# A change to a kernel

A Trainium2 kernel in raw Bass. Each change is traced through the code before it is run; then its result is given, and at the end why.

## The inputs

From the reference program:

~~~python
D_MODEL = 1024
BATCH = 1
SEQ = 256
DEPTH = 1
HEAD_DIM = 64
SWA_Q_HEADS = 8
SWA_KV_HEADS = 2
SWA_GROUP = SWA_Q_HEADS // SWA_KV_HEADS
WINDOW = 128
FOX_HEADS = 4
MLA_HEADS = 4
MLA_Q_RANK = 256
MLA_KV_RANK = 128
MLA_NOPE_DIM = 64
MLA_ROPE_DIM = 32
MLA_V_DIM = 64
ROPE_THETA = 10000.0
REL_BUCKETS = 32
REL_MAX_DIST = 128
D_FF = 2816
CONV_WIDTH = 3
Q_BLOCK = 128
EPS = 1e-6
NEG_INF = -1e30
SWA_WIDTH = SWA_Q_HEADS * HEAD_DIM
FOX_WIDTH = FOX_HEADS * HEAD_DIM
MLA_WIDTH = MLA_HEADS * MLA_V_DIM
MIX_WIDTH = SWA_WIDTH + FOX_WIDTH + MLA_WIDTH
SWA_COLS = (SWA_Q_HEADS + 2 * SWA_KV_HEADS) * HEAD_DIM
FOX_COLS = 3 * FOX_HEADS * HEAD_DIM + FOX_HEADS
MLA_COLS = MLA_Q_RANK + MLA_KV_RANK + MLA_ROPE_DIM
IN_COLS = SWA_COLS + FOX_COLS + MLA_COLS
MLA_QK_DIM = MLA_NOPE_DIM + MLA_ROPE_DIM
DEPTH_2 = 2
N_SB_HEADS = 8
N_MOBA_HEADS = 8
N_ATT_HEADS = N_SB_HEADS + N_MOBA_HEADS
ATT_W = N_ATT_HEADS * HEAD_DIM
SB_QBLOCK = 128
MOBA_BLOCK = 256
MOBA_TOPK = 3
NEG = -1e30
def setup_inputs(seed=0):
    out = dict(first_inputs(seed))
    for name, value in second_inputs(seed + 1).items():
        if name != "x":
            out[name + "_2"] = value
    return out
def setup_inputs(seed=0):
    import zlib
    import numpy as np
    out = dict(_drawn_inputs(seed))
    spreads = {}
    factors = {'swa_sinks': 3.27, 'conv_b': 2.961, 'ret_gn_2': 4.108}
    for name, (base, spread) in spreads.items():
        noise = np.random.default_rng([zlib.crc32(name.encode()), seed]).standard_normal(out[name].shape)
        drawn = base * np.exp(spread * noise) if base else spread * noise
        out[name] = __import__('jax').numpy.asarray(drawn.astype(out[name].dtype))
    for name, factor in factors.items():
        out[name] = (out[name] * factor).astype(out[name].dtype)
    return out
~~~

## The kernel

This version passes the check below. Parts that the changes do not touch are left out, as marked.

~~~python
import math
from contextlib import ExitStack
import concourse.bass as bass
import numpy as np
from concourse import mybir
F32 = mybir.dt.float32
F32R = mybir.dt.float32r
ACT = mybir.ActivationFunctionType
ALU = mybir.AluOpType
P = 128
S = 256
D = 1024
DT = D // P
FF = 2816
FT = FF // P
# ... lines 16 to 18 left out
NEG = -1e30
HD = 64
# ... lines 21 to 25 left out
RAW_SLOTS, SPLIT_SLOTS = 4, 2
# ... lines 27 to 34 left out
LAT0, LAT1, KA, QA0, ROWS0, ROWS1, MLA, QA1, QF, KF = range(10)
# ... lines 36 to 39 left out
EARLY_MIXED = 6
# ... lines 41 to 45 left out
        self.name, self.n, self.kt, self.nb, self.per_unit = name, n, kt, nb, per_unit
# ... lines 47 to 67 left out
def lay_out_phases():
    out, chunk, unit = {}, 0, 0
    for name, n, kt, nb, per in PHASES:
        ph = out[name] = Phase(name, n, kt, nb, per, chunk, unit)
        chunk, unit = chunk + n, unit + ph.units
    return out
PH = lay_out_phases()
ORDER = list(PH.values())
CHUNKS = sum(ph.n for ph in ORDER)
def phase_of(chunk):
    for ph in ORDER:
# ... lines 79 to 86 stand in the diff
    for at, steps_, f in ADA_STEPS:
        if at == name:
            return n + sum(f(i) for i in range(c))
        n += sum(f(i) for i in range(steps_))
def ada_here(name, c):
    return ADA_AT[name](c) if name in ADA_AT else 0
COLS = {}
# ... lines 94 to 101 left out
ARENA = 17152
# ... lines 103 to 109 stand in the diff
RET = [("q", 2048), ("k", 2048), ("v", 4096)] + TAB3 + [("inner", 1536), ("t", 2048), ("sq", 1024), ("g", 2048), ("rb", S)]
TAB1_AT = sum(n for _, n in ATT1[:ATT1.index(TAB1[0])])
TAB2_AT = sum(n for _, n in ATT2[:ATT2.index(TAB2[0])])
TAB3_AT = sum(n for _, n in RET[:RET.index(TAB3[0])])
class Step:
    def __init__(self, j, i=None):
        self.j, self.i = j, i
    def n(self, f):
        if self.i is None:
            return f(self.j)
        by = f(self.j + UNROLL) - f(self.j)
        return self.i * by + f(self.j) if by else f(self.j)
# ... lines 122 to 135 left out
PRE, LATENT, GROUP, GROUP_F, POST, FFNPRE, FFNPOST, L0, L0F, L1, L1F, FINAL = range(12)
# ... lines 137 to 140 left out
def norm_tiles(norm):
    return sum(NORM_GROUPS[norm])
def scaled_before(norm):
    return sum(norm_tiles(i) for i in range(norm))
def tiles_before(norm):
    return sum(norm_tiles(i) for i in SPLITS if i < norm)
def x_before(norm):
    return sum(norm_tiles(i) for i in RESIDUALS if i < norm)
def groups_before(norm):
    return sum(len(NORM_GROUPS[i]) for i in range(norm))
def gathered_before(norm):
    return sum(additions(i, n) for i in range(norm) for n in NORM_GROUPS[i])
def additions(norm, n):
    if norm in (PRE, GROUP, FFNPRE, L0):
        return 0
    return max(n - 1 - 3, 0)
def group_of(norm, k):
    at = 0
    for g, n in enumerate(NORM_GROUPS[norm]):
        if k < at + n:
            return g
        at += n
# ... lines 163 to 173 stand in the diff
    with ctx:
        def sb(name, n, dt=F32, parts=P):
            return ctx.enter_context(nc.sbuf_tensor(name, [parts, n], dt))
        def sem(name):
            return ctx.enter_context(nc.semaphore(name))
# ... lines 179 to 182 left out
        hid_hi, hid_lo = sb("hid_hi", FT * S, F32R), sb("hid_lo", FT * S, F32R)
        x = sb("x", DT * S)
        cols = sb("cols", NCOLS)
        ident, ones = sb("ident", P), sb("ones", S)
# ... lines 187 to 192 left out
        head_stat = sb("head_stat", 3 * 16)
        ret_stat, v_sums = sb("ret_stat", 2 * 32), sb("v_sums", 24)
        arena = sb("arena", ARENA)
        cond_silu = arena[:, ADA0 - D:ADA0]
        ada_raw = [arena[:, ADA0 + i * CHUNK:ADA0 + (i + 1) * CHUNK] for i in range(2)]
        def parts(table, end=ADA0 - D):
# ... lines 199 to 204 left out
        e0, a1, ff, a2, rt = parts(EARLY), parts(ATT1), parts(FFN), parts(ATT2), parts(RET, ARENA)
        a2["e"], a2["pT"] = arena[:, ADA0:ADA0 + 3072], arena[:, ADA0 + 3072:ADA0 + 3840]
# ... lines 207 to 212 stand in the diff
            return cols[0:rows, o + j:o + j + n]
# ... lines 214 to 224 stand in the diff
        raw_in = [sem(f"raw_in{i}") for i in range(RAW_SLOTS)]
# ... lines 226 to 231 left out
        ada_sum, ada_out, cond_in, cond_ready = (sem(n) for n in ("ada_sum", "ada_out", "cond_in", "cond_ready"))
        ones_filled, band_ps, band_ready = sem("ones_filled"), sem("band_ps"), sem("band_ready")
        sq_ready, ssum_ready, pre_added = sem("sq_ready"), sem("ssum_ready"), sem("pre_added")
# ... lines 235 to 239 left out
        rot_ready, rot_done, f_in, f_ln, f_ready = (sem(n) for n in (
            "rot_ready", "rot_done", "f_in", "f_ln", "f_ready"))
        scores, scores_read, exps, probs, trans, trans_out, pv, att_out, o_hi, o_tiles = (sem(n) for n in (
            "scores", "scores_read", "exps", "probs", "trans", "trans_out", "pv", "att_out", "o_hi", "o_tiles"))
# ... lines 244 to 251 left out
        def units_done(eng, unit):
            for b in range(2):
                n = (unit + 1 - b) // 2
                if n > 0:
                    eng.wait_ge(lin_free[b], n)
# ... lines 257 to 259 left out
        def leave(ins, unit):
            return ins.then_inc(lin_free[unit % 2], 1)
        def v3(ap, n):
            return ap.rearrange("p (a b) -> p a b", a=n)
# ... lines 264 to 267 left out
        hh, hl = h_hi[:, :], h_lo[:, :]
# ... lines 269 to 275 stand in the diff
            POST: (e0["y"], e0["sq"], e0["y"], lambda k: col("post", k), None, None, None),
            FFNPRE: (x[:, :], e0["sq"], e0["y"], lambda k: col("ffnpre", k), no_shift, hh, hl),
# ... lines 278 to 301 left out
        heads1 = [swa_head(n) for n in range(4)] + [mla_head(n) for n in range(4)] + [swa_head(n) for n in range(4, 8)] \
# ... lines 303 to 305 left out
        for n in range(8, 16):
            heads2.append(dict(parts=[(half(a2["q"], n // 2, n % 2), half(a2["k"], n // 2, n % 2))],
                               bias=(mask2[:, 0:P], mask2[:, P:384]), sink=None,
# ... lines 309 to 311 left out
        def three_of(ap, n):
            return ap[:, n % 3 * 384:(n % 3 + 1) * 384]
        def head_stats(n):
# ... lines 315 to 320 stand in the diff
        AT_DECAY = {11 + h: h for h in range(RET_H)}
# ... lines 322 to 340 left out
        block = ctx.enter_context(nc.Block())
        @block.sync
        def _(sp):
# ... lines 344 to 349 left out
            def load_ada(step, f):
                slot = f(step.j) % 2
                if f(step.j) >= 2:
                    sp.wait_ge(ada_out, step.n(lambda c: f(c) - 1))
                sp.dma_start(ada_raw[slot], dram["ada"][bass.ds(step.n(lambda c: f(c) * P), P), :]).then_inc(ada_in[slot], 16)
            def weights_of(ph):
                def load(step):
# ... lines 357 to 360 left out
                    src = dram[ph.name][bass.ds(step.n(lambda c: c * P), P), 0:n]
                    sp.dma_start(raw[slot][:, 0:n], src).then_inc(raw_in[slot], 16)
                return load
            def phase(ph):
# ... lines 365 to 375 stand in the diff
                        load(Step(c))
                        for m in range(ada_here(ph.name, c - 2) if c >= 2 else 0):
# ... lines 378 to 380 left out
            for ph in ORDER:
                if ph.name == "up":
                    sp.wait_ge(h_tiles, tiles_before(FFNPRE))
# ... lines 384 to 389 stand in the diff
                sp.wait_ge(x_tiles, x_before(FINAL) + k + DT // 2)
                cut = slice(k * S, (k + DT // 2) * S)
# ... lines 392 to 394 left out
        def _(pool):
# ... lines 396 to 428 left out
                        nc.gpsimd.tensor_tensor(rt["sq"][:, 0:512], rt["sq"][:, 0:512], rt["sq"][:, 512:1024], ALU.add)\
                            .then_inc(ret_added, 1)
                if i == FFNPRE:
                    steps(pool, PH["up"].n, 2, 1, hidden)
        @block.scalar
        def _(act):
            chain = [0]
            def link(ins):
                chain[0] += 1
                ins.then_inc(act_chain, 1)
                act.wait_ge(act_chain, chain[0])
# ... lines 440 to 478 left out
            nc.scalar.activation(busy[:, :], ones[:, :], ACT.Copy).then_inc(busy_ready, 1)
# ... lines 480 to 484 left out
            nc.scalar.activation(band, tra[0][0:8, 0:BAND], ACT.Copy).then_inc(band_ready, 1)
            warm_root(PRE)
# ... lines 487 to 492 stand in the diff
                act.wait_ge(scores_read, base + n + 1)
                if sink is not None:
                    nc.scalar.activation(hs[:, 6:8], hs[:, 2:4], ACT.Exp, bias=sink)
# ... lines 496 to 516 stand in the diff
                leave(nc.scalar.activation(to, bank[:, 0:to.shape[1]], ACT.Copy, scale=scale), UNIT_OF[c])
            qscale, mla_scale = HD ** -0.5, (HD + ROPE) ** -0.5
# ... lines 519 to 531 left out
            nc.scalar.activation(warm[:, LATENT:LATENT + 1], ones[:, 0:1], ACT.Exp)
# ... lines 533 to 553 stand in the diff
                else:
                    act.wait_ge(half_done, 2 * (MLA + 1))
# ... lines 556 to 558 left out
            hi(QA1, ahead=0)
# ... lines 560 to 605 stand in the diff
            hi(out0 + 3)
            hi(out0 + 4)
            def copy_units(ph, norm):
                per = ph.per_unit
                def leave_unit(step):
# ... lines 611 to 615 left out
                    nc.scalar.activation(NORM[norm][1][:, cut], bank, ACT.Square).then_inc(sq_ready, w // S)
# ... lines 617 to 640 left out
            hi(SPLIT_AHEAD[FFNPRE], ahead=1)
# ... lines 642 to 649 stand in the diff
                return cols[:, bass.ds(v, 1)]
# ... lines 651 to 872 left out
        def _(pe):
# ... lines 874 to 938 left out
            def keep_busy(n, bank=tra[1]):
                for _ in range(n):
                    nc.tensor.matmul(bank[:, 0:S], busy[:, 0:P], busy[:, :], start=True, stop=True)
            def sums(i, wait=0, bank=tra[1]):
                sq, k0, added = NORM[i][1], 0, gathered_before(i)
                keep_busy(wait, bank)
                for g, n in enumerate(NORM_GROUPS[i]):
# ... lines 946 to 948 left out
                    if i == PRE:
# ... lines 950 to 956 stand in the diff
                            ins = nc.tensor.matmul(sums_bank(i)[:, 2 * g + r:2 * g + r + 1], sq[:, k * S + r * P:k * S + r * P + P], ones[:, 0:1],
                                                   start=k == 0 and r == 0, stop=k0 + n == norm_tiles(i) and k == todo[-1] and r == 1,
                                                   skip_group_check=True)
                    k0 += n
                ins.then_inc(ssum_ready, 1)
# ... lines 962 to 968 left out
            def norm(i, wait=8, chain=14, tiles=8, bank=tra[1]):
                sums(i, wait, bank)
# ... lines 971 to 978 stand in the diff
            pe.wait_ge(onehot_in, 16)
            nc.tensor.matmul(tra[0][0:8, 0:BAND], col("rel", 0, 8, BUCKETS + 1), onehot, start=True, stop=True).then_inc(band_ps, 1)
            pe.wait_ge(ones_filled, 1)
            norm(PRE, 0, 8, 4)
            def score_head(n, base, head):
                out = sco[n % 2]
                if n >= 2:
                    pe.wait_ge(scores_read, base + n - 1)
                first, todo = True, []
                for q, k in head["parts"]:
                    todo.append((out[:, 0:P], q[:, 0:P], k[:, 0:P]))
                    todo.append((out[:, P:384], q[:, P:S], k))
                for m, (o, q, k) in enumerate(todo):
                    ins = nc.tensor.matmul(o, q, k, start=first, stop=m == len(todo) - 1, skip_group_check=True)
                    first = False
                ins.then_inc(scores, 1)
# ... lines 995 to 1002 left out
            def values(n, pT, v, pair):
                h = n % 2
                if pair >= 2 and h == 0:
                    if pair - 2 < PAIRS1:
                        pe.wait_ge(att_out, pair - 1)
                    else:
                        pe.wait_ge(o_tiles, pair - 1 - PAIRS1)
                o = att[pair % 2][HD * h:HD * h + HD, 0:S]
                nc.tensor.matmul(o, v(0), pT[:, 0:S], start=True, stop=False, skip_group_check=True)
                nc.tensor.matmul(o[:, P:S], v(1), pT[:, S:384], start=False, stop=True, skip_group_check=True)\
                    .then_inc(pv, 1)
# ... lines 1014 to 1024 left out
            def bank_free(unit):
                if unit >= 2:
                    pe.wait_ge(lin_free[unit % 2], unit // 2)
                return lin[unit % 2]
# ... lines 1029 to 1048 left out
            def value_rows(c, after):
                whi, wlo = weights(ph.chunk0 + c, Step(c), ph)
                for r in range(2):
# ... lines 1052 to 1054 left out
                    for k in range(4):
# ... lines 1056 to 1062 left out
                        ins = nc.tensor.matmul(out, h_lo[:, t:t + P], whi[:, w], start=False, stop=c == ROWS1 and k == 3,
                                               skip_group_check=True)
                        if r == 1 and k in (1, 3):
                            ins.then_inc(half_done, 1)
# ... lines 1067 to 1099 stand in the diff
            def rotate_keys():
# ... lines 1101 to 1112 stand in the diff
            def latent(unit, at, w0, tiles, width):
                for n, k in enumerate(tiles):
# ... lines 1115 to 1130 left out
            latent(1, 0, 2 * P, (0, 1), wide).then_inc(half_done, 1)
# ... lines 1132 to 1167 stand in the diff
            mixed = (hid_hi, hid_lo)
# ... lines 1169 to 1174 left out
            pe.wait_ge(scores_read, HEADS1)
# ... lines 1176 to 1179 left out
            for b in range(DT):
                if b == DT // 2:
                    second_half(ph, Step(4))
                for k in range(2):
# ... lines 1184 to 1187 left out
                    if k == 0 and b in (3, 7):
# ... lines 1189 to 1195 stand in the diff
                by_feature(ph, Step(0), (h_tiles, tiles_before(i)))
# ... lines 1197 to 1232 left out
                nc.tensor.matmul(att[r % 2][:, :], a2["perm"], rotated(r), start=True, stop=True).then_inc(rot_ready, 1)
# ... lines 1234 to 1293 left out
                        ins = nc.tensor.matmul(ssum[:, r:r + 1], rt["sq"][:, f * S + r * P:f * S + r * P + P], ones[:, 0:1],
                                               start=f == 0 and r == 0, stop=f == 1 and r == 1, skip_group_check=True)
# ... lines 1296 to 1324 left out
        def _(dve):
            chain = [0]
            def link(ins):
                chain[0] += 1
                ins.then_inc(dve_chain, 1)
                dve.wait_ge(dve_chain, chain[0])
            tt, stt, ts = nc.vector.tensor_tensor, nc.vector.scalar_tensor_tensor, nc.vector.tensor_scalar
            def lo(chunk, step=None, ph=None, ahead=None):
                if chunk >= CHUNKS or chunk in SPLIT_AHEAD.values() and ahead is None:
                    return
                of, c = phase_of(chunk)
                at = (lambda f: f(chunk)) if step is None else (lambda f: step.n(lambda c: f(ph.chunk0 + c + 1)))
                s = chunk % SPLIT_SLOTS
                for half, (a, b) in enumerate(of.halves(c)):
                    if ahead in (0, 1) and half != ahead:
                        continue
                    dve.wait_ge(hi_ready, at(lambda k: 2 * k + half + 1))
                    tt(w_lo[s][:, a:b], raw[chunk % RAW_SLOTS][:, a:b], w_hi[s][:, a:b].bitcast(F32), ALU.subtract)\
                        .then_inc(split_ready, 1)
# ... lines 1344 to 1412 left out
            def pieces(name, step):
                for m in range(ada_here(name, step.j)):
                    piece(step, lambda c, m=m: ada_before(name, c) + m)
# ... lines 1416 to 1423 left out
            dve.wait_ge(sq_ready, 8)
            link(tt(sq[:, 1024:1536], sq[:, 1024:1536], sq[:, 1536:2048], ALU.add))
            link(tt(sq[:, 0:512], sq[:, 0:512], sq[:, 1024:1536], ALU.add))
            tt(sq[:, 0:S], sq[:, 0:S], sq[:, S:2 * S], ALU.add).then_inc(pre_added, 1)
            norm_h(PRE, lambda: lo(0))
            def rotary(n, tile, cos, sin, nt):
                dve.wait_ge(rot_ready, n + 1)
                rot = ROT_BANK[n][:, 0:nt * S]
                link(tt(v3(tile, nt), v3(tile, nt), over(cos, nt), ALU.mult))
# ... lines 1433 to 1440 stand in the diff
                dve.wait_ge(scores, base + n + 1)
                if n >= 3:
                    dve.wait_ge(trans, base + n - 2)
                first = NEG * 3 if head["sink"] is None else head["sink"]
                nc.vector.tensor_tensor_reduce(s[:, 0:P], out[:, 0:P], head["bias"][0], 1.0, first, ALU.add, ALU.max, hs[:, 0:1])
                link(nc.vector.tensor_tensor_reduce(s[:, P:384], out[:, P:384], head["bias"][1], 1.0, first, ALU.add, ALU.max,
                                                    hs[:, 1:2]))
                ts(hs[:, 2:4], hs[:, 0:2], -1.0, None, ALU.mult).then_inc(scores_read, 1)
            def weigh_head(n, base, head, a):
                hs = head_stats(n)
                s = three_of(a["s"], n)
                dve.wait_ge(exps, base + n + 1)
                total = hs[:, 4:6]
                if head["sink"] is not None:
                    link(tt(hs[:, 8:10], hs[:, 4:6], hs[:, 6:8], ALU.add))
                    total = hs[:, 8:10]
                link(nc.vector.reciprocal(hs[:, 10:12], total))
                ts(s[:, 0:P], s[:, 0:P], hs[:, 10:11], None, ALU.mult)
                ts(s[:, P:384], s[:, P:384], hs[:, 11:12], None, ALU.mult).then_inc(probs, 1)
            def softmax_heads(heads, base, a, pair_out, after_first=None):
                score_head(0, base, heads[0], a)
                for n in range(len(heads)):
# ... lines 1463 to 1466 left out
                        pair_out((n - 3) // 2)
# ... lines 1468 to 1536 stand in the diff
            lo(out0 + 4)
# ... lines 1538 to 1541 left out
            dve.wait_ge(post_out, 4 - W_OUT_UNITS)
# ... lines 1543 to 1549 stand in the diff
                j = step.j - 1
                bank = lin[(ph.unit0 + j) % 2]
# ... lines 1552 to 1862 left out
    w_in = [blocks(m[:, :256]), blocks(np.concatenate([m[:, 256:384], np.tile(m[:, 384:416], (1, 4))], 1)),
            chunks(a[:, 512:640], P), blocks(a[:, order[:256]])]
# ... lines 1865 to 1872 left out
    mixed = np.concatenate([order, np.arange(768, 1024), np.arange(512, 768)])
# ... lines 1874 to 1884 left out
    at = [D * part + D // 2 * kind for kind in range(2) for part in range(2)]
    qkv = np.concatenate([i["att_w_qkv_2"][0][:, a:a + D // 2] for a in at] + [i["att_w_qkv_2"][0][:, 2 * D:]], 1)
# ... lines 1887 to 1899 left out
    turn = np.arange(P)[:, None] % 32
# ... lines 1901 to 1909 left out
        "sinks": np.tile(i["swa_sinks"][0][heads], (P, 1)),
# ... lines 1911 to 1914 left out
def program(nc, arrays):
    dram = {n: nc.dram_tensor(f"in_{n}", a.shape, F32, kind="ExternalInput").ap() for n, a in arrays.items()}
    dram["out"] = nc.dram_tensor("out_0", (P, DT * S), F32, kind="ExternalOutput").ap()
# ... lines 1918 to 1931 left out
~~~

## The check

Each version is built for the chip and then run in the instruction-level simulator with its race detector on. The run must end, and the outputs must be finite and agree with the reference within bounds. A version can fail by a data race, a semaphore race, a deadlock, NaN or inf, wrong values, a read of memory that it has not written, or a refusal by the build. The simulator fills memory that was never written with NaN and refuses most reads of bytes that still belong to an earlier tile.

## Change 1, to the kernel above

~~~diff
--- before.py
+++ after.py
@@ -79,8 +79,9 @@
         if chunk < ph.chunk0 + ph.n:
             return ph, chunk - ph.chunk0
 ADA_PIECES = 24
-ADA_STEPS = [("up", 22, lambda c: c % 2), ("down", 16, lambda c: int(c % 2 or c < 4)),
-             ("qkv", 12, lambda c: int(c < 5)), ("gu0", 22, lambda c: int(c % 2 or c == 0)), ("dn0", 16, lambda c: int(c % 2 or c < 4))]
+ADA_STEPS = [("w_in", 10, lambda c: int(c in (KA, QA0))), ("up", 22, lambda c: c % 2), ("down", 16, lambda c: c % 2),
+             ("qkv", 12, lambda c: int(c < 5)), ("att_o", 4, lambda c: int(c >= 2)),
+             ("gu0", 22, lambda c: int(c % 2 or c == 0)), ("dn0", 16, lambda c: c % 2)]
 ADA_AT = {name: f for name, _, f in ADA_STEPS}
 def ada_before(name, c):
     n = 0
@@ -103,7 +104,7 @@
 ADA0 = ARENA - 2 * CHUNK
 EARLY = [("y", 2048), ("sq", 2048)]
 ATT1 = [("qa", 1024), ("qf", 512), ("qn", 512), ("ka", 256), ("kf", 512), ("v", 2 * V_COLS), ("kn", 512), ("v_m", 512),
-        ("qr", 256), ("s", 1152), ("pT", 768), ("lat", 768), ("kr", 256), ("f_q", 256), ("f_k", 256), ("gate", 512),
+        ("qr", 256), ("s", 1536), ("pT", 768), ("lat", 768), ("kr", 256), ("f_q", 256), ("f_k", 256),
         ("bias", 2048)] + TAB1
 FFN = EARLY + [("u", 1024), ("g", 512), ("hid", 512)]
 ATT2 = [("q", 2048), ("k", 2048), ("v", 2048)] + TAB2 + [("z", 384 * 8), ("s", 1152)]
@@ -163,11 +164,6 @@
 HEADS1, HEADS2 = 16, 8
 SB_HEADS, STICK = 8, 4
 PAIR_TILE = [0, 1, 4, 5, 2, 3, 6, 7]
-SLOTS = [(0, None, None), (1, None, None), (2, 0, None), (3, 1, None), (None, 2, 0), (None, 3, 1),
-         (4, None, 2), (5, None, 3), (6, 4, None), (7, 5, 4), (8, 6, 5), (9, 7, 6), (10, 8, 7), (11, 9, 8), (None, 10, 9),
-         (12, 11, 10), (13, None, 11), (14, 12, None), (15, 13, 12), (None, 14, 13), (None, 15, 14), (None, None, 15)]
-SLOT_AT = {ROWS0: 0, ROWS1: 2, MLA: 4, QA1: 6, QF: 9, KF: 12}
-AFTER_W_IN = 15
 FILL = 3
 def build(nc, dram):
     ctx = ExitStack()
@@ -207,6 +203,7 @@
         a2["rot"] = diag[:, 0:2 * S]
         rt["rot"] = rt["t"][:, 0:2 * S]
         band, onehot = arena[0:8, 4096:4096 + BAND], arena[0:BUCKETS + 1, 4096 + BAND:4096 + 2 * BAND]
+        a1["gate"] = a1["lat"][:, 0:2 * S]
         a1["mixed"], a1["sq"] = arena[:, ADA0:ADA0 + DT * S], arena[:, ADA0 + DT * S:ADA0 + 2 * DT * S]
         def col(name, j, n=1, rows=P):
             o = COLS[name][0]
@@ -214,11 +211,11 @@
         psum = [ctx.enter_context(nc.psum_tensor(f"psum{i}", [P, 512], F32)) for i in range(8)]
         lin, sco, tra, att = psum[0:2], psum[2:4], psum[4:6], psum[6:8]
         ssum, rbc = sco[0][:, 0:6], sco[1][:, 0:S]
-        turned, side = tra
+        turned, side = tra, att[1]
         def sums_bank(i):
-            return {LATENT: side, GROUP: side, GROUP_F: turned, POST: side}[i][:, 0:6] if i in (LATENT, GROUP, GROUP_F, POST) else ssum
+            return {LATENT: side, GROUP: side, GROUP_F: turned[0], POST: side}[i][:, 0:6] if i in (LATENT, GROUP, GROUP_F, POST) else ssum
         def spread_bank(i, g):
-            return {LATENT: side, GROUP: side, GROUP_F: turned}[i][:, g * S:(g + 1) * S] if i in (LATENT, GROUP, GROUP_F) else rbc
+            return {LATENT: side, GROUP: side, GROUP_F: turned[0]}[i][:, g * S:(g + 1) * S] if i in (LATENT, GROUP, GROUP_F) else rbc
         x_in = [sem(f"x_in{i}") for i in range(2)]
         cols_in, tab1_in, tab2_in, tab3_in = (sem(n) for n in ("cols_in", "tab1_in", "tab2_in", "tab3_in"))
         onehot_in, ident_in, band_out, bias_in, y_out = sem("onehot_in"), sem("ident_in"), sem("band_out"), sem("bias_in"), sem("y_out")
@@ -269,7 +266,7 @@
         no_shift = lambda k: None
         NORM = {
             PRE: (x[:, :], e0["sq"], e0["y"], lambda k: col("pre", k), no_shift, hh, hl),
-            LATENT: (a1["lat"], a1["sq"], a1["lat"], lambda k: col("qlat", k) if k < 2 else col("kvlat", 0), no_shift, hid_hi, hid_lo),
+            LATENT: (a1["lat"], a1["s"], a1["lat"], lambda k: col("qlat", k) if k < 2 else col("kvlat", 0), no_shift, hid_hi, hid_lo),
             GROUP: (a1["mixed"], a1["sq"], a1["mixed"], lambda k: col("group", k), no_shift, hid_hi, hid_lo),
             GROUP_F: (a1["mixed"][:, EARLY_MIXED * S:], a1["sq"][:, EARLY_MIXED * S:], a1["mixed"][:, EARLY_MIXED * S:],
                       lambda k: col("group", EARLY_MIXED + k), no_shift, hid_hi[:, EARLY_MIXED * S:], hid_lo[:, EARLY_MIXED * S:]),
@@ -315,6 +312,11 @@
             return head_stat[:, 16 * (n % 3):16 * (n % 3) + 16]
         def two(ap, n):
             return ap[:, n % 2 * 384:(n % 2 + 1) * 384]
+        def pair_of(ap, p):
+            return ap[:, p % 2 * 768:(p % 2 + 1) * 768]
+        def pair_stats(p, what):
+            o = 24 * (p % 2) + 4 * ("max", "neg", "sum", "sink", "total", "part").index(what)
+            return head_stat[:, o:o + 4]
         def ret_head(first):
             return lambda c: (c - first) // 2 if c >= first and (c - first) % 2 == 0 and c < first + 2 * RET_H else None
         AT_SCORES = {10 + h: h for h in range(RET_H)}
@@ -365,11 +367,11 @@
                 load = weights_of(ph)
                 def one(step):
                     load(step)
-                    if ph.name == "w_in" and step.j == 3:
+                    if ph.name == "w_in" and step.j == 1:
                         sp.dma_start(cond_silu, dram["cond"]).then_inc(cond_in, 16)
                     if ph.name == "w_in" and step.j == 2:
                         sp.dma_start(arena[:, TAB1_AT:TAB1_AT + dram["tab1"].shape[1]], dram["tab1"]).then_inc(tab1_in, 16)
-                    for m in range(ada_here(ph.name, step.j)):
+                    for m in range(ada_here(ph.name, step.j) if ph.name != "att_o" else 0):
                         load_ada(step, lambda c, m=m: ada_before(ph.name, c) + m)
                 if ph.name == "qkv":
                     for c in range(ph.n):
@@ -384,6 +386,9 @@
                     sp.dma_start(arena[:, TAB2_AT:TAB2_AT + dram["tab2"].shape[1]], dram["tab2"]).then_inc(tab2_in, 16)
                 if ph.name == "gu0":
                     sp.wait_ge(o_tiles, 8)
+                    for c in range(PH["att_o"].n):
+                        for m in range(ada_here("att_o", c)):
+                            load_ada(Step(c), lambda c, m=m: ada_before("att_o", c) + m)
                     sp.dma_start(arena[:, TAB3_AT:TAB3_AT + dram["tab3"].shape[1]], dram["tab3"]).then_inc(tab3_in, 16)
                 phase(ph)
             for k in (0, DT // 2):
@@ -487,6 +492,8 @@
             hi(0)
             root(PRE)
             round_h(PRE)
+            act.wait_ge(cond_in, 16)
+            nc.scalar.activation(cond_silu, cond_silu, ACT.Silu).then_inc(cond_ready, 1)
             def exp_head(n, base, a, sink):
                 hs = head_stats(n)
                 s = three_of(a["s"], n)
@@ -496,21 +503,27 @@
                 nc.scalar.activation(s[:, 0:P], s[:, 0:P], ACT.Exp, bias=hs[:, 2:3], accum_out=hs[:, 4:5])
                 nc.scalar.activation(s[:, P:384], s[:, P:384], ACT.Exp, bias=hs[:, 3:4], accum_out=hs[:, 5:6])\
                     .then_inc(exps, 1)
-            def copy_turned(n):
-                act.wait_ge(trans, n + 1)
-                if n >= 2:
-                    act.wait_ge(pv, n - 1)
-                nc.scalar.activation(two(a1["pT"], n), turned[:, 0:384], ACT.Copy).then_inc(trans_out, 1)
-            def slot(i):
-                score, turn, value = SLOTS[i]
-                if turn is not None:
-                    copy_turned(turn)
-                if score is not None:
-                    exp_head(score, 0, a1, heads1[score]["sink"])
-                if value is not None and value % 2:
-                    act.wait_ge(att_out, value // 2 + 1)
-                    k = PAIR_TILE[value // 2] * S
-                    nc.scalar.activation(a1["sq"][:, k:k + S], a1["mixed"][:, k:k + S], ACT.Square).then_inc(sq_ready, 1)
+            def exp_pair(p):
+                for h in range(2):
+                    n = 2 * p + h
+                    neg, sums_, sinks = (pair_stats(p, w)[:, 2 * h:2 * h + 2] for w in ("neg", "sum", "sink"))
+                    s = pair_of(a1["s"], p)[:, 384 * h:384 * h + 384]
+                    act.wait_ge(scores_read, n + 1)
+                    if heads1[n]["sink"] is not None:
+                        nc.scalar.activation(sinks, neg, ACT.Exp, bias=heads1[n]["sink"])
+                    nc.scalar.activation(s[:, 0:P], s[:, 0:P], ACT.Exp, bias=neg[:, 0:1], accum_out=sums_[:, 0:1])
+                    nc.scalar.activation(s[:, P:384], s[:, P:384], ACT.Exp, bias=neg[:, 1:2], accum_out=sums_[:, 1:2])\
+                        .then_inc(exps, 1)
+            def copy_pair(p):
+                for h in range(2):
+                    act.wait_ge(trans, 2 * p + h + 1)
+                    if p and h == 0:
+                        act.wait_ge(pv, 2 * p)
+                    nc.scalar.activation(a1["pT"][:, 384 * h:384 * h + 384], turned[h][:, 0:384], ACT.Copy).then_inc(trans_out, 1)
+            def square_pair(p):
+                act.wait_ge(att_out, p + 1)
+                k = PAIR_TILE[p] * S
+                nc.scalar.activation(a1["sq"][:, k:k + S], a1["mixed"][:, k:k + S], ACT.Square).then_inc(sq_ready, 1)
             def leave_features(c, to, scale=1.0):
                 act.wait_ge(half_done, 2 * (c + 1))
                 bank = lin[UNIT_OF[c] % 2]
@@ -533,21 +546,20 @@
             round_h(LATENT)
             leave_features(QA0, a1["qa"][:, 0:512], qscale)
             hi(ROWS1, ahead=0)
-            slot(0)
+            exp_pair(0)
             hi(ROWS1, ahead=1)
-            slot(1)
             def leave_rows(r):
                 to = a1["gate"][:, S + r * P:S + r * P + P].rearrange("p (a b) -> p a b", a=4)
                 nc.scalar.activation(to, lin[r][:, 384:V_COLS].unsqueeze(2).to_broadcast([P, 4, 32]), ACT.Copy)
                 leave(nc.scalar.activation(v_rows1[:, r, :], lin[r][:, 0:V_COLS], ACT.Copy), UNIT_OF[ROWS0] + r)
             hi(MLA, ahead=0)
-            slot(2)
+            exp_pair(1)
             hi(MLA, ahead=1)
             act.wait_ge(v_rows, 1)
             leave_rows(0)
             act.wait_ge(half_done, 2 * (ROWS1 + 1))
             leave_rows(1)
-            slot(3)
+            copy_pair(0)
             def leave_latent(u, *todo):
                 if u < MLA_UNITS - 1:
                     act.wait_ge(mla_units, u + 1)
@@ -560,46 +572,51 @@
             act.wait_ge(band_out, 16)
             leave_latent(0, (a1["qn"], 0, 512, mla_scale))
             leave_latent(1, (a1["qr"], 0, 256, mla_scale), (a1["kn"][:, 0:256], 256, 512, 1.0))
-            slot(4)
             leave_latent(2, (a1["kn"][:, 256:512], 0, 256, 1.0), (a1["v_m"][:, 0:256], 256, 512, 1.0))
             hi(QA1, ahead=1)
             leave_latent(3, (a1["v_m"][:, 256:512], 0, 256, 1.0))
-            slot(5)
+            copy_pair(1)
+            square_pair(0)
             hi(QF, ahead=0)
-            slot(6)
+            exp_pair(2)
+            square_pair(1)
             hi(QF, ahead=1)
-            slot(7)
             g, a = a1["gate"][:, 0:S], a1["gate"][:, S:2 * S]
             act.wait_ge(gate_turned, 1)
             link(nc.scalar.activation(g, side[:, 0:S], ACT.Identity, bias=col("fbias", 0)))
-            nc.scalar.activation(a, g, ACT.Abs).then_inc(f_in, 1)
-            slot(8)
+            link(nc.scalar.activation(a, g, ACT.Abs))
+            nc.scalar.activation(a, a, ACT.Exp, scale=-1.0).then_inc(f_in, 1)
             leave_features(QA1, a1["qa"][:, 512:1024], qscale)
             hi(KF, ahead=0)
-            slot(9)
+            exp_pair(3)
+            copy_pair(2)
+            hi(KF, ahead=1)
             act.wait_ge(f_in, 1)
-            link(nc.scalar.activation(a, a, ACT.Exp, scale=-1.0))
             nc.scalar.activation(a, a, ACT.Ln, bias=ones[:, 0:1]).then_inc(f_ln, 1)
-            hi(KF, ahead=1)
-            slot(10)
-            slot(11)
+            square_pair(2)
+            exp_pair(4)
+            copy_pair(3)
             leave_features(QF, a1["qf"], qscale)
             out0 = PH["w_out"].chunk0
-            hi(out0, ahead=0)
-            slot(12)
-            hi(out0, ahead=1)
-            slot(13)
+            hi(out0)
+            square_pair(3)
+            exp_pair(5)
+            copy_pair(4)
             leave_features(KF, a1["kf"])
-            slot(14)
-            hi(out0 + 1)
-            for i in range(AFTER_W_IN, 19):
-                slot(i)
+            square_pair(4)
+            copy_pair(5)
+            exp_pair(6)
+            hi(out0 + 1, ahead=0)
+            square_pair(5)
+            exp_pair(7)
+            copy_pair(6)
             warm_root(GROUP)
-            slot(19)
+            hi(out0 + 1, ahead=1)
             root(GROUP)
-            slot(20)
-            slot(21)
+            square_pair(6)
+            copy_pair(7)
             round_h(GROUP)
+            square_pair(7)
             hi(out0 + 2)
             root(GROUP_F)
             round_h(GROUP_F)
@@ -642,8 +659,6 @@
             square_residual(FFNPRE, POST)
             root(FFNPRE)
             round_h(FFNPRE)
-            act.wait_ge(cond_in, 16)
-            nc.scalar.activation(cond_silu, cond_silu, ACT.Silu).then_inc(cond_ready, 1)
             ph = PH["up"]
             cw, cb = COLS["conv_w"][0], COLS["conv_b"][0]
             def at_col(v):
@@ -950,7 +965,7 @@
                         todo = [0]
                         pe.wait_ge(pre_added, 1)
                     for k in todo:
-                        pe.wait_ge(sq_ready, scaled_before(i) + (norm_tiles(i) if i == GROUP else k + 1))
+                        pe.wait_ge(sq_ready, scaled_before(i) + k + 1)
                         if gathered and k == k0:
                             pe.wait_ge(sq_added, added)
                         for r in range(2):
@@ -971,8 +986,8 @@
                 keep_busy(chain, bank)
                 spread(i)
                 keep_busy(tiles, bank)
-            def rotate(n, perm, src, width=S):
-                return nc.tensor.matmul(tra[n % 2][:, 0:width], perm, src, start=True, stop=True)
+            def rotate(bank, perm, src):
+                return nc.tensor.matmul(bank[:, 0:S], perm, src, start=True, stop=True)
             pe.wait_ge(busy_ready, 1)
             keep_busy(16)
             pe.wait_ge(cols_in, 16)
@@ -1067,33 +1082,49 @@
                         elif r == 0 and k == 3 and c == ROWS1:
                             ins.then_inc(v_rows, 1)
                     after[r]()
-            def turn1(n):
-                s = three_of(a1["s"], n)
-                pe.wait_ge(probs, n + 1)
-                if n:
-                    pe.wait_ge(trans_out, n)
-                for m in range(3):
-                    ins = nc.tensor.transpose(turned[:, m * P:(m + 1) * P], s[:, m * P:(m + 1) * P], ident[:, :])
-                ins.then_inc(trans, 1)
-            def slot(i):
-                score, turn, value = SLOTS[i]
-                if score is not None:
-                    score_head(score, 0, heads1[score])
-                if turn is not None:
-                    if i >= AFTER_W_IN:
-                        keep_busy(FILL, lin[1])
-                    turn1(turn)
-                if value is not None:
-                    if i >= AFTER_W_IN:
-                        keep_busy(FILL, lin[1])
-                    pe.wait_ge(trans_out, value + 1)
-                    values(value, two(a1["pT"], value), heads1[value]["v"], value // 2)
-            def at_slot(i, *before):
-                def run():
-                    for f in before:
-                        f()
-                    slot(i)
-                return run
+            def score_pair(p):
+                if p:
+                    pe.wait_ge(scores_read, 2 * p)
+                ways = [[(out, q, k) for q, k in heads1[2 * p + h]["parts"] for out, q, k in (
+                    (sco[h][:, P:384], q[:, P:S], k), (sco[h][:, 0:P], q[:, 0:P], k[:, 0:P]))] for h in range(2)]
+                last = len(ways[0]) - 1
+                for m in range(last + 1):
+                    for h in range(2):
+                        out, q, k = ways[h][m]
+                        ins = nc.tensor.matmul(out, q, k, start=m == 0, stop=m == last, skip_group_check=True)
+                        if m == last:
+                            ins.then_inc(scores, 1)
+            def turn_pair(p):
+                pe.wait_ge(probs, p + 1)
+                if p:
+                    pe.wait_ge(trans_out, 2 * p)
+                for h in range(2):
+                    for m in range(3):
+                        at = 384 * h + P * m
+                        ins = nc.tensor.transpose(turned[h][:, m * P:(m + 1) * P], pair_of(a1["s"], p)[:, at:at + P], ident[:, :])
+                    ins.then_inc(trans, 1)
+            def value_pair(p):
+                if p:
+                    pe.wait_ge(att_out, p)
+                pe.wait_ge(trans_out, 2 * p + 2)
+                for kt in range(2):
+                    for h in range(2):
+                        v, pT = heads1[2 * p + h]["v"](kt), a1["pT"][:, 384 * h:384 * h + 384]
+                        o = att[0][HD * h:HD * h + HD, 0:S]
+                        if kt == 0:
+                            nc.tensor.matmul(o, v, pT[:, 0:S], start=True, stop=False, skip_group_check=True)
+                        else:
+                            ins = nc.tensor.matmul(o[:, P:S], v, pT[:, S:384], start=False, stop=True, skip_group_check=True)
+                ins.then_inc(pv, 2)
+            def sum_pair(p):
+                k = PAIR_TILE[p]
+                pe.wait_ge(sq_ready, scaled_before(GROUP) + p + 1)
+                for r in range(2):
+                    g = 2 * group_of(GROUP, k) + r
+                    ins = nc.tensor.matmul(side[:, g:g + 1], a1["sq"][:, k * S + r * P:k * S + r * P + P], ones[:, 0:1],
+                                           start=p == 0 and r == 0, stop=p == EARLY_MIXED - 1 and r == 1, skip_group_check=True)
+                if p == EARLY_MIXED - 1:
+                    ins.then_inc(ssum_ready, 1)
             ph = PH["w_in"]
             features(ph, LAT0, bank_free(0), 2, DT, first_tiles=(h_tiles, 0))
             features(ph, LAT1, bank_free(1), 2, DT)
@@ -1101,12 +1132,18 @@
                 pe.wait_ge(band_ready, 1)
                 pe.wait_ge(tab1_in, 16)
                 units_done(pe, 2)
-                rotate(0, a1["perm"], a1["kr"]).then_inc(rot_ready, 1)
+                rotate(tra[0], a1["perm"], a1["kr"]).then_inc(rot_ready, 1)
             features(ph, KA, bank_free(2), 1, DT, hooks={4: rotate_keys})
             sums(LATENT)
             features(ph, QA0, bank_free(3), 2, DT, hooks={11: lambda: spread(LATENT)})
-            value_rows(ROWS0, (at_slot(0, lambda: units_done(pe, 4)), at_slot(1)))
-            value_rows(ROWS1, (at_slot(2, lambda: pe.wait_ge(rot_done, 1)), at_slot(3)))
+            def first_scores():
+                units_done(pe, 4)
+                score_pair(0)
+            def second_scores():
+                pe.wait_ge(rot_done, 1)
+                score_pair(1)
+            value_rows(ROWS0, (first_scores, lambda: None))
+            value_rows(ROWS1, (second_scores, lambda: turn_pair(0)))
             whi, wlo = weights(MLA, Step(MLA), ph)
             pe.wait_ge(h_tiles, tiles_before(GROUP))
             up, wide = 2 * 384, 384
@@ -1132,36 +1169,58 @@
             second_half(ph, Step(MLA))
             latent(1, 1, up, (2,), P).then_inc(mla_units, 1)
             units_done(pe, 6)
-            slot(4)
+            value_pair(0)
             bank_free(8)
             latent(2, 0, up + P, (2,), P)
             latent_v(2, 1, 0).then_inc(mla_units, 1)
             bank_free(9)
             latent_v(3, 0, 1).then_inc(half_done, 1)
             units_done(pe, 8)
-            rotate(1, a1["perm"], a1["qr"]).then_inc(rot_ready, 1)
-            slot(5)
-            def rotated_all():
+            rotate(side, a1["perm"], a1["qr"]).then_inc(rot_ready, 1)
+            turn_pair(1)
+            def latent_scores():
                 units_done(pe, 10)
                 pe.wait_ge(rot_done, 2)
+                score_pair(2)
+                value_pair(1)
             def turn_gates():
                 for r in range(2):
                     ins = nc.tensor.matmul(side[:, r * P:(r + 1) * P], a1["gate"][:, S + r * P:S + r * P + P], ident[:, :],
                                            start=True, stop=True)
                 ins.then_inc(gate_turned, 1)
-            features(ph, QA1, bank_free(10), 2, DT, hooks={5: at_slot(6, rotated_all), 10: at_slot(7, turn_gates)})
-            slot(8)
-            features(ph, QF, bank_free(11), 2, DT, hooks={5: at_slot(9), 10: at_slot(10, lambda: units_done(pe, 11))})
-            slot(11)
-            features(ph, KF, bank_free(12), 2, DT, hooks={5: at_slot(12), 10: at_slot(13)})
-            slot(14)
+            def scores_and_turn(p, unit=0):
+                def run():
+                    units_done(pe, unit)
+                    score_pair(p)
+                    turn_pair(p - 1)
+                return run
+            def values_and_sums(p, *tiles):
+                def run():
+                    value_pair(p)
+                    for t in tiles:
+                        sum_pair(t)
+                return run
+            features(ph, QA1, bank_free(10), 2, DT, hooks={5: latent_scores, 11: turn_gates})
+            features(ph, QF, bank_free(11), 2, DT, hooks={2: scores_and_turn(3), 9: values_and_sums(2), 13: scores_and_turn(4, 11)})
+            pe.wait_ge(f_in, 1)
+            features(ph, KF, bank_free(12), 2, DT, hooks={3: values_and_sums(3, 0, 1, 2), 8: scores_and_turn(5), 15: values_and_sums(4, 3)})
             units_done(pe, 13)
             pe.wait_ge(f_ready, 1)
-            for i in range(AFTER_W_IN, 19):
-                slot(i)
-            sums(GROUP)
-            for i in range(19, len(SLOTS)):
-                slot(i)
+            score_pair(6)
+            sum_pair(4)
+            turn_pair(5)
+            keep_busy(2 * FILL, lin[1])
+            value_pair(5)
+            score_pair(7)
+            keep_busy(2 * FILL, lin[1])
+            sum_pair(5)
+            turn_pair(6)
+            keep_busy(2 * FILL, lin[1])
+            value_pair(6)
+            keep_busy(2 * FILL, lin[1])
+            turn_pair(7)
+            keep_busy(2 * FILL, lin[1])
+            value_pair(7)
             keep_busy(FILL, lin[1])
             spread(GROUP)
             ph = PH["w_out"]
@@ -1189,7 +1248,7 @@
                         ins.then_inc(half_done, 1)
                 if b % 2:
                     ins.then_inc(post_done, 1)
-            norm(POST, bank=turned)
+            norm(POST, bank=turned[1])
             norm(FFNPRE, 16)
             def up_phase(name, i):
                 ph = PH[name]
@@ -1433,8 +1492,8 @@
                 tmp = ROT_TMP[n]
                 link(tt(v3(tmp, nt), v3(rot, nt), over(sin, nt), ALU.mult))
                 tt(tile, tile, tmp, ALU.add).then_inc(rot_done, 1)
-            ROT_BANK = tra + att + att
-            ROT_TMP = [a1["gate"][:, 0:S]] * 2 + [a2["rot"]] * 4
+            ROT_BANK = [tra[0], side] + att + att
+            ROT_TMP = [a1["f_q"], a1["f_k"]] + [a2["rot"]] * 4
             def score_head(n, base, head, a):
                 hs = head_stats(n)
                 s, out = three_of(a["s"], n), sco[n % 2]
@@ -1468,69 +1527,95 @@
                     if n == 0 and after_first:
                         after_first()
                 pair_out(len(heads) // 2 - 1)
-            def pair_to_mixed(j):
-                dve.wait_ge(pv, 2 * j + 2)
-                k = PAIR_TILE[j] * S
-                nc.vector.tensor_copy(a1["mixed"][:, k:k + S], att[j % 2][:, 0:S]).then_inc(att_out, 1)
-            def slot(i):
-                score, _, value = SLOTS[i]
-                if score is not None:
-                    score_head(score, 0, heads1[score], a1)
-                if value is not None and value % 2:
-                    pair_to_mixed(value // 2)
-                if i and SLOTS[i - 1][0] is not None:
-                    weigh_head(SLOTS[i - 1][0], 0, heads1[SLOTS[i - 1][0]], a1)
+            def score_pair(p):
+                for h in range(2):
+                    n = 2 * p + h
+                    head, top = heads1[n], pair_stats(p, "max")[:, 2 * h:2 * h + 2]
+                    s = pair_of(a1["s"], p)[:, 384 * h:384 * h + 384]
+                    dve.wait_ge(scores, n + 1)
+                    if p >= 2:
+                        dve.wait_ge(trans, 2 * (p - 2) + h + 1)
+                    first = NEG * 3 if head["sink"] is None else head["sink"]
+                    nc.vector.tensor_tensor_reduce(s[:, 0:P], sco[h][:, 0:P], head["bias"][0], 1.0, first, ALU.add, ALU.max, top[:, 0:1])
+                    link(nc.vector.tensor_tensor_reduce(s[:, P:384], sco[h][:, P:384], head["bias"][1], 1.0, first, ALU.add, ALU.max,
+                                                        top[:, 1:2]))
+                    ts(pair_stats(p, "neg")[:, 2 * h:2 * h + 2], top, -1.0, None, ALU.mult).then_inc(scores_read, 1)
+            def weigh_pair(p):
+                dve.wait_ge(exps, 2 * p + 2)
+                total, part = pair_stats(p, "sum"), pair_stats(p, "part")
+                if heads1[2 * p]["sink"] is not None:
+                    total = pair_stats(p, "total")
+                    link(tt(total, pair_stats(p, "sum"), pair_stats(p, "sink"), ALU.add))
+                link(nc.vector.reciprocal(part, total))
+                s = v3(pair_of(a1["s"], p), 2)
+                for at, block in ((slice(0, P), 0), (slice(P, 384), 1)):
+                    parts_ = part[:, block:4:2].unsqueeze(2).to_broadcast([P, 2, at.stop - at.start])
+                    ins = tt(s[:, :, at], s[:, :, at], parts_, ALU.mult)
+                ins.then_inc(probs, 1)
+            def pair_to_mixed(p):
+                dve.wait_ge(pv, 2 * p + 2)
+                k = PAIR_TILE[p] * S
+                nc.vector.tensor_copy(a1["mixed"][:, k:k + S], att[0][:, 0:S]).then_inc(att_out, 1)
             lo(LAT1)
             lo(KA)
+            dve.wait_ge(cond_ready, 1)
+            pieces("w_in", Step(KA))
             lo(QA0)
             dve.wait_ge(tab1_in, 16)
             rotary(0, a1["kr"], a1["cos"], a1["sin"], 1)
             rstd(LATENT)
+            pieces("w_in", Step(QA0))
             lo(ROWS0)
             tiles_of(LATENT)
             dve.wait_ge(bias_in, 16)
             lo(ROWS1, ahead=0)
-            slot(0)
+            score_pair(0)
             lo(ROWS1, ahead=1)
-            slot(1)
+            weigh_pair(0)
             lo(MLA, ahead=0)
-            slot(2)
+            score_pair(1)
             lo(MLA, ahead=1)
-            slot(3)
+            weigh_pair(1)
             lo(QA1, ahead=0)
-            slot(4)
+            pair_to_mixed(0)
             lo(QA1, ahead=1)
             rotary(1, a1["qr"], a1["cos"], a1["sin"], 1)
-            slot(5)
             lo(QF, ahead=0)
-            slot(6)
+            score_pair(2)
+            pair_to_mixed(1)
             lo(QF, ahead=1)
-            slot(7)
-            slot(8)
+            weigh_pair(2)
             lo(KF, ahead=0)
-            slot(9)
+            score_pair(3)
             lo(KF, ahead=1)
-            slot(10)
+            weigh_pair(3)
+            pair_to_mixed(2)
             g, a = a1["gate"][:, 0:S], a1["gate"][:, S:2 * S]
             dve.wait_ge(f_ln, 1)
             link(stt(a, g, 0.0, a, ALU.min, ALU.subtract))
             link(nc.vector.tensor_tensor_scan(g, ones[:, :], a, 0.0, ALU.mult, ALU.add))
             ts(a1["f_q"], g, col("fsel", 0), col("fsel", 1), ALU.mult, ALU.add)
             ts(a1["f_k"], g, col("fsel", 2), col("fsel", 3), ALU.mult, ALU.add).then_inc(f_ready, 1)
-            slot(11)
+            score_pair(4)
             out0 = PH["w_out"].chunk0
             lo(out0, ahead=0)
-            slot(12)
+            weigh_pair(4)
+            pair_to_mixed(3)
             lo(out0, ahead=1)
-            slot(13)
-            slot(14)
-            lo(out0 + 1)
-            for i in range(AFTER_W_IN, 20):
-                slot(i)
+            score_pair(5)
+            pair_to_mixed(4)
+            weigh_pair(5)
+            score_pair(6)
+            lo(out0 + 1, ahead=0)
+            pair_to_mixed(5)
+            weigh_pair(6)
+            score_pair(7)
+            lo(out0 + 1, ahead=1)
             rstd(GROUP)
-            slot(20)
-            slot(21)
+            weigh_pair(7)
+            pair_to_mixed(6)
             tiles_of(GROUP)
+            pair_to_mixed(7)
             lo(out0 + 2)
             norm_h(GROUP_F)
             lo(out0 + 3)
@@ -1543,7 +1628,6 @@
             norm_residual(POST)
             lo(SPLIT_AHEAD[FFNPRE], ahead=1)
             norm_h(FFNPRE)
-            dve.wait_ge(cond_ready, 1)
             ph = PH["up"]
             cw = COLS["conv_w"][0]
             def taps(step):
~~~

### Trace

1. Hunks in the diff's order.
- `ADA_STEPS`: two pieces move to `w_in` (KA, QA0), two to `att_o`, and `down`/`dn0` shrink.
- `ATT1`: `s` goes from 1152 to 1536 columns, and `gate` becomes an alias of `lat[:, 0:512]`.
- `SLOTS` removed.
- `turned` becomes both banks of `tra`, `side` becomes `att[1]`, and the norm banks follow.
- LATENT squares go to `a1["s"]`.
- `pair_of` is added for the halves of `s`, and `pair_stats` over `head_stat`.
- SP: `cond` at step 1, and `att_o` pieces loaded before `gu0`.
- ACT: early Silu, `exp_pair`, `copy_pair`, `square_pair`, new order.
- PE: `score_pair`, `turn_pair`, `value_pair`, `sum_pair`, new hooks. `rotate` takes a bank.
- DVE: `score_pair`, `weigh_pair`, `pair_to_mixed`, new order, rotary temporaries in `f_q`/`f_k`.

2. Do the ada pieces still total 48 (2 × `ADA_PIECES`)? New: 2 + 11 + 8 + 5 + 2 + 12 + 8 = 48. Old: 11 + 10 + 5 + 12 + 10 = 48. The calls of `pieces` for `att_o` are in left-out lines. The two early pieces land in the two slots from `ADA0` on, where `mixed` and `sq` also live; DVE reads them before its own `pair_to_mixed(0)`, ACT's `square_pair(0)` waits for `att_out` >= 1, and the later `up` loads wait on `h_tiles` for FFNPRE. Closed for `w_in`.

3. Does `gate` in `lat` clobber a live latent? ACT `leave_rows(0)` writes columns 256 to 383 after `v_rows` >= 1. That needs ROWS1's split, which DVE issues after `tiles_of(LATENT)`. The Trainium skill ("PSUM", engine versus sequencer) gives VectorE a strict FIFO, with updates attached to completion, so the reads are over. LATENT squares occupy `s[:, 0:768]`. DVE's first write there waits for `scores` >= 1, issued on PE after `sums(LATENT)`, and matmuls complete in order.

4. `side` = `att[1]`. Its users in turn, up to the GROUP spread, are the LATENT sums and spread, `rotate` of `qr`, `turn_gates`, the GROUP sums and the GROUP spread. PE waits for `h_tiles` before the MLA work, for `rot_done` >= 2 before `turn_gates`, and for `f_in` >= 1 before KF, whose hook 3 issues `sum_pair(0)`. Each earlier reader has finished. `sum_pair` starts only at p = 0, r = 0, so later columns find clear bits and overwrite, then accumulate.

5. Does `value_pair` lose a partial sum? Order: h0 start, h1 start, h0 add, h1 add, all in `att[0]`. h0 writes partitions 0 to 63 and h1 writes 64 to 127. As "PSUM — Partial Sum Buffer" in the Trainium skill states, `first_mm` clears only the written 32-partition quadrants, so h1 leaves h0's bits set. `score_pair` puts head h in bank `sco[h]`, with one start per bank on its first matmul. The arithmetic survives.

6. `pair_stats`: offsets reach 24 + 20 + 4 = 48, the size of `head_stat`. `part[:, block:4:2]` picks (0, 2) or (1, 3), the two heads' values for one query block. All operands of the broadcast multiply are in SBUF, legal for VectorE. Good.

7. First-layer waits, first trip: PE raises `scores` to 2; DVE raises `scores_read` to 2; ACT raises `exps` to 2. DVE `weigh_pair(0)` raises `probs` to 1; `turn_pair(0)` waits for 1 and raises `trans` to 2. ACT raises `trans_out` to 2, and `value_pair(0)` raises `pv` to 2.

8. Middle trip, p = 3: the QF hook at 2 scores it after `scores_read` >= 6 and turns pair 2 after `probs` >= 3. ACT `copy_pair(2)` needs `trans` 6 and precedes `hi(KF, ahead=1)`. DVE `weigh_pair(3)` then raises `probs` to 4 for the hook at 13. Last, p = 7: `turn_pair(7)` waits for `probs` >= 8 and `trans_out` >= 14, which `weigh_pair(7)` and `copy_pair(6)` supply. No cycle in the first layer, given that hooks 13 and 15 are reached; the body of `features` is left out.

9. Totals on leaving the first layer: `scores`, `scores_read`, `exps`, `trans`, `trans_out` and `pv` each reach 16, as before. `att_out` reaches 8, as before. `probs` is different. The old `weigh_head` gave `.then_inc(probs, 1)` for each of 16 heads; the new `weigh_pair` has `ins.then_inc(probs, 1)` once per pair, so the total is 8.

10. Does the second layer notice? `softmax_heads(heads, base, a, ...)` and `weigh_head(n, base, head, a)` remain, and the first layer now uses neither, nor did its old slots use `softmax_heads`. So they serve the 8 heads of `heads2`. Their siblings count with a base that continues the 16 heads: `pe.wait_ge(scores_read, base + n - 1)`, `dve.wait_ge(exps, base + n + 1)`, `dve.wait_ge(trans, base + n - 2)`. `weigh_head` raises only `probs` on its last write to `s`, so that is the signal PE needs before it transposes the normalised scores.

11. The second layer's turning helper lies in left-out lines, so its text is not visible. Its required count follows from the passing version, where `probs` was already 16 on entry: a wait ordering head n after its weights has to ask for 16 + n + 1. A threshold based on 8 would have been met before any second-layer weight was computed. No hunk touches those lines, and no hunk adds the missing 8 increments.

12. By hand after the change: second-layer head 0 is weighed and `probs` goes from 8 to 9. PE waits for 17. DVE can score and weigh further heads, but its `score_head(3)` waits for `trans` >= base + 1, i.e. 17, while `trans` stays at 16. With heads 0 to 2 weighed, `probs` is at most 11. Even all 8 heads would give only 16. PE never transposes, and ACT and DVE wait behind it.

13. Weighing: the first layer's new aliases and banks close. The leading finding is the lost `probs` count, a stall on every schedule in the second layer's first turn. The unseen wait is inferred from what the passing version needs. A left-out consumer of the `att_o` pieces is a lesser risk, and it too would stall. The forecast is a hang.

Verdict before the run: it deadlocks (chance of passing: 13 in 100).

### Result

The version deadlocked.

~~~text
DeadlockException: Deadlock detected!
simulate(): machine quiescent with 26 timeline(s) still parked — deadlock:
  Core 0: PE waits for DVE, DVE waits for PE.
  The program has branches, so an instruction said to be still to come may never run.
  Core 0: PE is stuck at I-5321 (Matmult, kernel.py:1016): probs (Sem158) is 10 and must be >= 17. DVE I-9870 (TensorScalarPtr, kernel.py:1518) would add 1, but comes 8 instructions after I-9861, wh
~~~

## Trying a fix

Steps 9 to 12 found this. PE's `probs` count of 10 is 8 from `weigh_pair` plus two second-layer heads; the demanded 17 is likely 16 + 0 + 1. `weigh_pair` must add 2, and `turn_pair` must wait for `2 * p + 2`. The DVE part is cut.

~~~diff
--- before.py
+++ after.py
@@ -1096,5 +1096,5 @@
                             ins.then_inc(scores, 1)
             def turn_pair(p):
-                pe.wait_ge(probs, p + 1)
+                pe.wait_ge(probs, 2 * p + 2)
                 if p:
                     pe.wait_ge(trans_out, 2 * p)
@@ -1552,5 +1552,5 @@
                     parts_ = part[:, block:4:2].unsqueeze(2).to_broadcast([P, 2, at.stop - at.start])
                     ins = tt(s[:, :, at], s[:, :, at], parts_, ALU.mult)
-                ins.then_inc(probs, 1)
+                ins.then_inc(probs, 2)
             def pair_to_mixed(p):
                 dve.wait_ge(pv, 2 * p + 2)
~~~

Eight pairs now leave `probs` at 16, so second-layer head 0 brings it to 17. Each first-layer turn still waits for its own pair's weights, and `pv` already takes an increment of 2 from one instruction. No space total changes. The `att_o` pieces are the main remaining risk: their consumer is in left-out lines, and a missing one would stall or give wrong values after this point. The repair is more likely to pass than not. Chance of passing: 75 in 100.

The patched version passed the check.

The run confirms that the two `probs` lines suffice in the simulator; the patched version was not run on a chip. No run tested either hunk alone. The patch cures the fault and gives up no overlap: the turn still follows its own pair's weights. Adding 1 on each of the two multiplies in `weigh_pair` would supply the same total. The forecast's doubt about the `att_o` pieces did not show.

## Why change 1 failed

The deciding rule, from the code and the message, is that a wait is met only by increments that are issued. Before the change, one increment per head kept the total equal to the base from which the second layer counts.

A chip would hang too: the Trainium skill ("Debugging Trainium Hangs") lists unsatisfiable semaphore waits among the usual causes. Not run on a chip.

The trace in hindsight. The forecast was right, and by the real cause. Step 9 decided it by comparing each semaphore's total on leaving the first layer; steps 10 to 12 followed the shortage into the second layer.

Step 12 gives a bound that holds, "With heads 0 to 2 weighed, `probs` is at most 11", but the run stopped short of it. The message shows 10, so heads 0 and 1 were weighed and head 2 was not. The loop body of `softmax_heads` that places the weighing is left out.

Step 11 inferred the threshold of the left-out wait; the message confirms 17 for the wait that blocks PE. Step 2 left open the consumer of the `att_o` pieces, and step 8 the body of `features`. Both doubts are settled for the simulator by the patched version, which changes only the `probs` lines.

To carry over. When per-head work is regrouped into pairs, add up each semaphore's total at the end of that section and compare it with the base from which unchanged later code counts. If the increment per pair changes, recheck every wait on that semaphore inside the section, and rescale each one that must still stand for the same event.
